# A change to a kernel

A Trainium2 kernel in Tile. Each change is traced through the code before it is run; then its result is given, and at the end why.

## The inputs

From the reference program:

~~~python
D_MODEL = 1024
BATCH = 1
SEQ = 1024
DEPTH = 1
HEAD_DIM = 64
GRID_W = 64
NA_HEADS = 8
NA_KH_MAX = 8
NA_KW = 16
NA_QCB = NA_KW
NA_SPAN = 2 * NA_KW
SW_HEADS = 8
SW_KV_HEADS = 2
SW_WINDOW = 128
SW_BLOCK = 128
T5_BUCKETS = 32
T5_MAX_DIST = 128
FFN_HIDDEN = -(-8 * D_MODEL // (3 * 256)) * 256
A_W = NA_HEADS * HEAD_DIM
B_QW = SW_HEADS * HEAD_DIM
B_KVW = SW_KV_HEADS * HEAD_DIM
IN_WIDTHS = [A_W, A_W, A_W, B_QW, B_KVW, B_KVW, D_MODEL, D_MODEL]
IN_WIDTH = sum(IN_WIDTHS)
IN_SPLITS = list(np.cumsum(IN_WIDTHS)[:-1])
RMS_EPS = 1e-6
NEG_INF = -1e30
kernel_name = "hybrid_natten_swa_gated_encoder_block"
_drawn_inputs = setup_inputs
def setup_inputs(seed: int = 0) -> dict:
    key = jax.random.key(seed)
    ks = jax.random.split(key, 18)
    f32 = jnp.float32
    def w(k, shape, fan_in):
        return jax.random.normal(k, shape, f32) * fan_in ** -0.5
    def gain(k, shape):
        return 1.0 + 0.05 * jax.random.normal(k, shape, f32)
    return {
        "x": jax.random.normal(ks[0], (BATCH, SEQ, D_MODEL), f32),
        "norm_mix": gain(ks[1], (DEPTH, D_MODEL)),
        "w_in": w(ks[2], (DEPTH, D_MODEL, IN_WIDTH), D_MODEL),
        "q_norm_a": gain(ks[3], (DEPTH, HEAD_DIM)),
        "k_norm_a": gain(ks[4], (DEPTH, HEAD_DIM)),
        "rpb_a": 0.1 * jax.random.normal(ks[5], (DEPTH, 2 * NA_KH_MAX - 1, 2 * NA_KW - 1, NA_HEADS), f32),
        "q_norm_b": gain(ks[6], (DEPTH, HEAD_DIM)),
        "k_norm_b": gain(ks[7], (DEPTH, HEAD_DIM)),
        "sink_b": 1.0 + 0.5 * jax.random.normal(ks[8], (DEPTH, SW_HEADS), f32),
        "t5_table": 0.1 * jax.random.normal(ks[9], (T5_BUCKETS, SW_HEADS), f32),
        "w_branch_a": w(ks[10], (DEPTH, A_W, D_MODEL), A_W),
        "w_branch_b": w(ks[11], (DEPTH, B_QW, D_MODEL), B_QW),
        "w_out": w(ks[12], (DEPTH, D_MODEL, D_MODEL), D_MODEL),
        "norm_ffn": gain(ks[13], (DEPTH, D_MODEL)),
        "w_gate": w(ks[14], (DEPTH, D_MODEL, FFN_HIDDEN), D_MODEL),
        "w_up": w(ks[15], (DEPTH, D_MODEL, FFN_HIDDEN), D_MODEL),
        "w_down": w(ks[16], (DEPTH, FFN_HIDDEN, D_MODEL), FFN_HIDDEN),
    }
def setup_inputs(seed=0):
    import zlib
    import numpy as np
    out = dict(_drawn_inputs(seed))
    spreads = {}
    factors = {'norm_mix': 5.489,
     'q_norm_a': 8.0,
     'k_norm_a': 8.0,
     'rpb_a': 6.878,
     'q_norm_b': 8.0,
     'k_norm_b': 8.0,
     'sink_b': 8.0,
     't5_table': 8.0,
     'norm_ffn': 6.508}
    for name, (base, spread) in spreads.items():
        noise = np.random.default_rng([zlib.crc32(name.encode()), seed]).standard_normal(out[name].shape)
        drawn = base * np.exp(spread * noise) if base else spread * noise
        out[name] = __import__('jax').numpy.asarray(drawn.astype(out[name].dtype))
    for name, factor in factors.items():
        out[name] = (out[name] * factor).astype(out[name].dtype)
    return out
~~~

## The kernel

This version passes the check below. Parts that the changes do not touch are left out, as marked.

~~~python
from contextlib import ExitStack
import numpy as np
import concourse.bass as bass
import concourse.tile as tile
from concourse import mybir
from concourse.masks import make_identity
from concourse._compat import with_exitstack
F32 = mybir.dt.float32
F32R = mybir.dt.float32r
AF = mybir.ActivationFunctionType
ALU = mybir.AluOpType
AX = mybir.AxisListType
T = 1024
D = 1024
FFN = 2816
HD = 64
NEG = -1e30
EPS = 1e-6
@with_exitstack
def block_kernel(ctx, tc, x, xt, small, w_in, rpb, t5, w_ba, w_bb, w_out, w_gate, w_up, w_down,
                 onehot, swmask, namask, out):
    nc = tc.nc
    P = 128
    cst = ctx.enter_context(tc.tile_pool(name="cst", bufs=1))
    big = ctx.enter_context(tc.tile_pool(name="big", bufs=1))
    wp = ctx.enter_context(tc.tile_pool(name="wp", bufs=1))
    psp = ctx.enter_context(tc.tile_pool(name="psp", bufs=1, space=bass.MemoryType.PSUM))
    drp = ctx.enter_context(tc.tile_pool(name="drp", bufs=1, space=bass.MemoryType.DRAM))
    ctx.enter_context(tc.manual_schedule(engines={mybir.EngineType.PE}))
    BANKS = {"pj": 3, "s": 2, "t": 2, "o": 1}
    RING = ("pj", "pj", "s", "s", "t", "t", "pj", "o")
    def bank(tag, name):
        return psp.tile([P, 512], F32, tag=tag, name=name, bufs=BANKS[tag])
    def f(ap):
        return ap.bitcast(F32)
    def split(hi, lo, src, eng=None):
        nc.scalar.copy(hi, src)
        (eng or nc.vector).tensor_tensor(lo, src, f(hi), ALU.subtract)
    NWU = 8
    def w_hi(name):
        return wp.tile([P, 512], F32R, tag="whi", name=name + "h", bufs=NWU)
    def w_lo(name):
        return wp.tile([P, 512], F32R, tag="wlo", name=name + "l", bufs=NWU)
    def w_stage(name):
        return wp.tile([P, 1024], F32, tag="wst", name=name + "s", bufs=2)
    def slot_u(nm, dt=F32):
        return big.tile([P, T], dt, tag="U", name=nm, bufs=8)
    def slot_v(nm, dt=F32):
        return big.tile([P, T], dt, tag="V", name=nm, bufs=8)
    def feature_tiles(nm):
        return (big.tile([P, 8, T], F32R, tag="Lh", name=nm + "h", bufs=1),
                big.tile([P, 8, T], F32R, tag="Ll", name=nm + "l", bufs=1))
    def half_cols(h):
        return slice(h * 512, h * 512 + 512)
    def tok(t):
        return slice(t * P, (t + 1) * P)
    ident = cst.tile([P, P], F32, name="ident")
    make_identity(nc, ident)
    mhalf = cst.tile([P, 8], F32, name="mhalf")
    nc.gpsimd.memset(mhalf, -0.5)
    cols = cst.tile([P, 28], F32, name="cols")
    gmix = cols[:, 0:8]
    gq = {"a": cols[:, 8:9], "b": cols[:, 10:11]}
    gk = {"a": cols[:, 9:10], "b": cols[:, 11:12]}
    nsink = cols[:, 12:20]
    gffn = cols[:, 20:28]
    def rsqrt_mean(dst, ss, n, width):
        nc.gpsimd.tensor_scalar(dst, ss, 1.0 / n, EPS, op0=ALU.mult, op1=ALU.add)
        nc.gpsimd.tensor_tensor(dst, dst, mhalf[:, :width], ALU.pow)
    hTh, hTl = feature_tiles("hT")
    xts = [(slot_u if i < 4 else slot_v)(f"x{i}") for i in range(8)]
    def load_x(i):
        nc.sync.dma_start(xts[i], x[tok(i), :])
    def norm_x(i):
        ss = cst.tile([P, 2], F32, tag="ss", name=f"ssm{i}", bufs=2)
        rs = cst.tile([P, 1], F32, tag="rs", name=f"rsm{i}", bufs=2)
        junk = slot_u(f"junk{i}")
        if i == 0:
            a, b = half_cols(0), half_cols(1)
            nc.scalar.activation(junk[:, a], xts[i][:, a], AF.Square, accum_out=ss[:, 0:1])
            nc.vector.tensor_tensor_reduce(junk[:, b], xts[i][:, b], xts[i][:, b], 1.0, 0.0,
                                           ALU.mult, ALU.add, ss[:, 1:2])
            nc.gpsimd.tensor_tensor(rs, ss[:, 0:1], ss[:, 1:2], ALU.add)
            rsqrt_mean(rs, rs, D, 1)
        else:
            nc.scalar.activation(junk, xts[i], AF.Square, accum_out=ss[:, 0:1])
            rsqrt_mean(rs, ss[:, 0:1], D, 1)
        nc.vector.tensor_scalar_mul(xts[i], xts[i], rs)
    def put_features(k, c, tp):
        nc.scalar.activation(hTh[:, k, c], tp, AF.Copy, scale=gmix[:, k:k + 1])
        nc.vector.scalar_tensor_tensor(hTl[:, k, c], tp, gmix[:, k:k + 1], f(hTh[:, k, c]),
                                       op0=ALU.mult, op1=ALU.subtract)
    def load_small():
        nc.sync.dma_start(cols, small)
        nc.vector.tensor_scalar_mul(nsink, nsink, -1.0)
        for b in "ab":
            nc.vector.tensor_scalar_mul(gq[b], gq[b], HD ** -0.5)
    def features(p):
        tps = [bank("st"[b // 2], f"tp{p}_{b}") for b in range(4)]
        for j in range(2):
            for k in range(8):
                nc.tensor.transpose(tps[k % 4][:, tok(2 * (k // 4) + j)], xts[2 * p + j][:, tok(k)], ident)
        for k in range(8):
            put_features(k, slice(p * 256, p * 256 + 256), tps[k % 4][:, (k // 4) * 256:(k // 4) * 256 + 256])
    warm = cst.tile([P, 1], F32, name="warm")
    nc.scalar.activation(warm, mhalf[:, 0:1], AF.Exp)
    load_x(0)
    load_x(1)
    load_small()
    o_dram = drp.tile([8 * P, T], F32, name="o_dram")
    swe = drp.tile([8, 512], F32, name="swe")
    nae = drp.tile([64, 744], F32, name="nae")
    vnat = drp.tile([2 * T, HD], F32, name="vnat")
    order = [("na", 0), ("sw", 0), ("na", 1), ("sw", 1), ("na", 2), ("na", 3)]
    def group_columns(kind, idx):
        if kind == "na":
            return ((128 * idx, 128), (512 + 128 * idx, 128), (1024 + 128 * idx, 128)), 2, 2
        return ((1536 + 256 * idx, 256), (2048 + 64 * idx, 64), (2176 + 64 * idx, 64)), 4, 1
    class GroupWeights:
        def __init__(self, gi, spare=()):
            self.gi, self.spare = gi, spare
            self.ranges = group_columns(*order[gi])[0]
            self.st, self.his, self.los = [], [], []
        def load(self, u):
            st = (self.spare[u - 2] if self.spare and u > 1 else w_stage(f"wg{self.gi}_{u}"))[:, :768]
            st = st.rearrange("p (k c) -> p k c", k=2)
            c0 = 0
            for off, w in self.ranges:
                nc.sync.dma_start(st[:, :, c0:c0 + w],
                                  w_in[0, u * 256:(u + 1) * 256, off:off + w].rearrange("(k p) c -> p k c", p=P))
                c0 += w
            self.st.append(st)
        def split(self, k):
            hi, lo = w_hi(f"wg{self.gi}_{k}"), w_lo(f"wg{self.gi}_{k}")
            split(hi[:, :384], lo[:, :384], self.st[k // 2][:, k % 2, :], nc.gpsimd if k % 2 and self.gi > 1 else nc.vector)
            self.his.append(hi)
            self.los.append(lo)
        def all(self):
            for u in range(4):
                self.load(u)
                self.split(2 * u)
                self.split(2 * u + 1)
            return self
    groups = {}
    ready = set()
    att = {}
    def pop(pending):
        if pending:
            pending.pop(0)()
            if len(pending) == 1:
                pending.pop(0)()
    def projection(gi, weights, pending, after=None):
        kind, idx = order[gi]
        ap = att["pool"]
        b = "a" if kind == "na" else "b"
        _, nq, nk = group_columns(kind, idx)
        nh, nqk = nq + nk, (nq + nk) * HD
        his, los = weights.his, weights.los
# ... lines 159 to 161 left out
        k1 = [slot_v(f"k1{gi}_{j}", F32R) for j in range(nk)]
        k2 = [slot_v(f"k2{gi}_{j}", F32R) for j in range(nk)]
        groups[gi] = (q, k1, k2, v)
        qns, late_v = [], []
        def layout(s0):
            sw = kind == "sw"
            def spot(tp, rows, j):
                return tp[rows, :].rearrange("p (r s c) -> p s r c", s=4, r=16)[:, j] if sw else tp[rows, tok(j)]
            def rows16(z):
                return z.rearrange("p (r x) -> p r x", r=16) if sw else z
            def put(z, rows):
                if not sw:
                    return z[rows, s0 * P:(s0 + 4) * P]
                return z[rows, :].rearrange("p (r h x) -> p r h x", r=16, h=2)[:, :, s0 // 4, :]
            def put_both(z, own, oth, src, g):
                nc.scalar.activation(put(z, own), rows16(src), AF.Copy, scale=g)
                nc.vector.scalar_tensor_tensor(put(z, oth), rows16(src), g, f(put(z, own)),
                                               op0=ALU.mult, op1=ALU.subtract)
            def pair(p_):
                tq = bank("pj", f"tq{gi}_{s0}_{p_}")
                for j in range(4):
                    nc.tensor.transpose(spot(tq, slice(0, P), j), qns[s0 + j][:, tok(p_)], ident)
                for e in range(2):
                    own, oth = slice(e * HD, e * HD + HD), slice(HD - e * HD, 2 * HD - e * HD)
                    put_both(q[2 * p_ + e], own, oth, tq[own, :], gq[b][own, :])
            def keys():
                tk = bank("pj" if gi else "o", f"tk{gi}_{s0}")
                for j in range(4):
                    nc.tensor.transpose(spot(tk, slice(0, nk * HD), j), qns[s0 + j][:, nq * HD:nqk], ident)
                for e in range(nk):
                    own, oth = slice(e * HD, e * HD + HD), slice(HD - e * HD, 2 * HD - e * HD)
                    put_both(k1[e], own, oth, tk[own, :], gk[b][own, :])
                    for c in ([slice(0, T)] if s0 and kind == "sw" else
                              [slice(s0 * P, s0 * P + 512)] if kind == "na" else []):
                        nc.sync.dma_start(f(k2[e][oth, c]), f(k1[e][own, c]))
                        nc.sync.dma_start(f(k2[e][own, c]), f(k1[e][oth, c]))
            def done():
                if s0 == 4:
                    if late_v:
                        split(v[0][:, :, 0, :], v[0][:, :, 1, :], late_v.pop())
                    ready.add(gi)
            return [keys] + [lambda p_=p_: pair(p_) for p_ in range(nq // 2)] + [done]
        for t in range(8):
            ps = bank("pj", f"pj{gi}_{t}")
            for k in range(8):
                lh, ll = hTh[:, k, tok(t)], hTl[:, k, tok(t)]
                nc.tensor.matmul(ps[:, :384], lh, his[k][:, :384], start=(k == 0), stop=False)
                nc.tensor.matmul(ps[:, :384], lh, los[k][:, :384], start=False, stop=False)
                nc.tensor.matmul(ps[:, :384], ll, his[k][:, :384], start=False, stop=(k == 7))
                if (t % 4, k) in ((0, 6), (1, 3), (2, 1)):
                    pop(pending)
                if after and t == 6 and k in (3, 7):
                    after.load(k // 4)
                if after and t == 7 and k:
                    after.split(k - 1)
                    if k in (2, 4):
                        after.load(k // 2 + 1)
                yield 0.489
            ss = ap.tile([P, 8], F32, tag="ss", name=f"ss{gi}_{t}", bufs=2)
            qn = ap.tile([P, 320], F32, tag="qn", name=f"qn{gi}_{t}", bufs=5)
            nc.scalar.activation(qn[:, :nqk], ps[:, :nqk], AF.Square)
            nc.vector.tensor_reduce(ss[:, :nh], qn[:, :nqk].rearrange("p (h e) -> p h e", e=HD),
                                    axis=AX.X, op=ALU.add)
            rsqrt_mean(ss[:, :nh], ss[:, :nh], HD, nh)
            if kind == "na":
                for j in range(nk):
                    split(v[j][:, t, 0, :], v[j][:, t, 1, :], ps[:, nqk + j * HD:nqk + j * HD + HD])
            else:
                vs = ap.tile([P, HD], F32, tag="vs", name=f"vs{gi}_{t}", bufs=2)
                nc.scalar.copy(vs, ps[:, nqk:384])
                dst = vnat[idx * T + t * 8:idx * T + t * 8 + 1, :]
                nc.sync.dma_start(bass.AP(dst.tensor, dst.offset, [[64 * HD, 16], [HD, 8], [1, HD]]), vs)
                if t == 7:
                    vr = slot_v(f"vr{gi}")[:, :512].rearrange("p (b e) -> p b e", e=HD)
                    nc.sync.dma_start(vr, vnat[idx * T:(idx + 1) * T, :].rearrange("(b p) e -> p b e", p=P))
                    late_v.append(vr)
            nc.vector.tensor_mul(qn[:, :nqk].rearrange("p (h e) -> p h e", e=HD),
                                 ps[:, :nqk].rearrange("p (h e) -> p h e", e=HD),
                                 ss[:, :nh].unsqueeze(2).to_broadcast([P, nh, HD]))
            qns.append(qn)
            if after and t == 7:
                after.split(7)
            if t % 4 == 3:
                pending += layout(t - 3)
    def load_units(nm, src, n):
        st = w_stage(nm).rearrange("p (k c) -> p k c", c=P)
        nc.sync.dma_start(st[:, :n, :], src.rearrange("(k p) c -> p k c", p=P))
        blocks = []
        for u in range(n // 4):
            hi, lo = w_hi(f"{nm}_{u}"), w_lo(f"{nm}_{u}")
            split(hi, lo, st[:, 4 * u:4 * u + 4, :].rearrange("p k c -> p (k c)"))
            blocks += [(hi[:, tok(kk)], lo[:, tok(kk)]) for kk in range(4)]
        return blocks
    def product(ps, blocks, mh, ml, c):
        n = len(blocks)
        for k, (wh, wl) in enumerate(blocks):
            nc.tensor.matmul(ps, wh, mh[k][:, c], start=(k == 0), stop=False)
            nc.tensor.matmul(ps, wh, ml[k][:, c], start=False, stop=False)
            nc.tensor.matmul(ps, wl, mh[k][:, c], start=False, stop=(k == n - 1))
            yield 0.648
    def run(gen):
        for _ in gen:
            pass
    hTh_k, hTl_k = [hTh[:, k] for k in range(8)], [hTl[:, k] for k in range(8)]
    def gate_weights(br, d):
        off = (2304, 3328)[br] + d * P
        return load_units(f"wg{br}{d}", w_in[0, :, off:off + P], 8)
    early = {}
    o_rows = {}
    def load_o(r):
        o_rows[r] = slot_u(f"oTh{r}", F32R), slot_v(f"oTl{r}", F32R)
        st = w_stage(f"ol{r}")
        nc.sync.dma_start(st, o_dram[tok(r), :])
        split(*o_rows[r], st)
    def filler(pending):
        for gi in range(1, len(order)):
            for i, cost in enumerate(projection(gi, weights[gi], pending, weights.get(gi + 1))):
                if gi == len(order) - 1 and i == 58:
                    wg = gate_weights(1, 0)
                yield cost
        for d, br in ((0, 1), (1, 1), (0, 0)):
            wg_next = None
            for half in range(2):
                if half and br:
                    wg_next = gate_weights(*((0, 0) if d else (1, 1)))
                pg = early[d, br, half] = bank("pj", f"pg{d}_{br}_{half}")
                for k, cost in enumerate(product(pg, wg, hTh_k, hTl_k, half_cols(half))):
                    if (half, k) in ((0, 6), (1, 3), (2, 1)):
                        pop(pending)
                    yield cost
                if br:
                    raw = wp.tile([P, 512], F32, tag=("whi", "wlo")[half], name=f"graw{d}_{half}", bufs=NWU)
                    (nc.vector.tensor_copy if half else nc.scalar.copy)(raw, pg)
                    early[d, br, half] = raw
            wg = wg_next
    pending = []
    w0_stage = [slot_u("wst2"), slot_u("wst3")]
    weights = {gi: GroupWeights(gi, w0_stage if gi == 0 else ()) for gi in range(len(order))}
    norm_x(0)
    norm_x(1)
    idle = bank("o", "idle")
    for i in range(26):
        nc.tensor.transpose(idle[:, tok(i % 4)], ident, ident)
    features(0)
    for u in range(2):
        weights[0].load(u)
    load_x(2)
    for u in range(2, 4):
        weights[0].load(u)
    for k in range(8):
        weights[0].split(k)
    for i in range(3, 8):
        load_x(i)
    with tc.tile_pool(name="at", bufs=1) as ap:
        att["pool"] = ap
        first = projection(0, weights[0], pending, weights[1])
        for i, _ in enumerate(first):
            if i in (7, 23, 39):
                norm_x((i + 9) // 8)
                norm_x((i + 17) // 8)
            if i in (13, 28, 44):
                features((i + 4) // 16)
            if i == 30:
                for h in range(8):
                    src = rpb[h:h + 1, :, :]
                    nc.sync.dma_start(nae[8 * h:8 * h + 8, :].rearrange("p (a b) -> p a b", b=24),
                                      bass.AP(src.tensor, src.offset, [[1, 8], [31, 31], [1, 24]]))
        anti = ap.tile([P, P], F32, name="anti")
        nc.gpsimd.memset(anti, 0.0)
        nc.gpsimd.affine_select(out=anti, in_=anti, compare_op=ALU.not_equal, fill=1.0,
                                base=-(P - 1), pattern=[[1, P]], channel_multiplier=1)
        def window_table():
            oh = ap.tile([P, 512], F32, tag="bias", name="oh", bufs=2)
            swm = ap.tile([P, 512], F32, tag="bias", name="swm", bufs=2)
            t5s = ap.tile([P, 8], F32, name="t5s")
            nc.scalar.dma_start(oh[:32, :], onehot)
            nc.scalar.dma_start(swm[:8, :], swmask)
            nc.scalar.dma_start(t5s[:32, :], t5)
            pe = bank("t", "pswe")
            nc.tensor.matmul(pe[:8, :], t5s[:32, :8], oh[:32, :], start=True, stop=True)
            nc.vector.tensor_add(swm[:8, :], pe[:8, :], swm[:8, :])
            nc.sync.dma_start(swe, swm[:8, :])
        window_table()
        def bias_table(kind, h):
            raw = ap.tile([P, 384], F32, tag="braw", name=f"br{kind}{h}", bufs=1)
            if kind == "na":
                src, steps = nae[8 * h:8 * h + 1, 0:384], [[24, 16], [744, 8], [1, 384]]
            else:
                src, steps = swe[h:h + 1, 0:384], [[1, P], [1, 384]]
            nc.sync.dma_start(raw, bass.AP(src.tensor, src.offset, steps))
            bt = ap.tile([P, 768], F32, tag="bias", name=f"b{kind}{h}", bufs=2)
            if kind == "na":
                nc.sync.dma_start(bt, namask)
            pb = bank("t", f"pb{kind}{h}")
            nc.tensor.matmul(pb[:, :384], anti, raw, start=True, stop=True)
            if kind == "sw":
                nc.vector.tensor_copy(bt[:, :384], pb[:, :384])
                return lambda qb: bt[:, 128:384] if qb == 0 else (bt[:, 0:256] if qb == 7 else bt[:, 0:384])
            v = pb[:, :384].rearrange("p (a d b) -> p d a b", a=16, d=3)
            for o in (0, 384):
                nc.vector.tensor_add(
                    bt[:, o:o + 384].rearrange("p (d a b) -> p d a b", d=3, a=16), v,
                    bt[:, o:o + 384].rearrange("p (d a b) -> p d a b", d=3, a=16))
            return lambda qb: bt[:, 512:768] if qb == 0 else (bt[:, 384:640] if qb == 7 else bt[:, 0:384])
        heads = []
        for gi, (kind, idx) in enumerate(order):
# ... lines 368 to 371 left out
        def scores(hd, qb):
# ... lines 373 to 381 left out
            E = ap.tile([P, 388], F32, tag="E", name="E" + nm_, bufs=5)
            nm = ap.tile([P, 2], F32, tag="nm", name="nm" + nm_, bufs=5)
            sw = hd["kind"] == "sw"
            sk = nsink[:, hd["h"]:hd["h"] + 1]
            nc.vector.tensor_tensor_reduce(E[:, :n], s[:, :n], hd["bias"](qb), -1.0, sk if sw else 1e30,
                                           ALU.add, ALU.min, nm[:, 0:1])
# ... lines 388 to 395 left out
        def flip(hd, kb):
            q0, q1 = max(0, kb - 1), min(7, kb + 1)
            n = (q1 - q0 + 1) * P
            nm_ = f"{hd['gi']}_{hd['hl']}_{kb}"
            tp = bank("t", "tp" + nm_)
            for j, qq in enumerate(range(q0, q1 + 1)):
                ko = (kb - max(0, qq - 1)) * P
                nc.tensor.transpose(tp[:, tok(j)], hd["E"][qq][:, ko:ko + P], ident)
            ph = ap.tile([P, 384], F32R, tag="ph", name="ph" + nm_, bufs=4)
            pl = ap.tile([P, 384], F32R, tag="pl", name="pl" + nm_, bufs=4)
            split(ph[:, :n], pl[:, :n], tp[:, :n])
            hd["P"][kb] = (ph, pl)
        def store_half(hd, half):
            gi, e = hd["gi"], hd["hl"] % 2
            pair = (gi, hd["hl"] // 2)
            if pair not in of_tiles:
                of_tiles[pair] = ap.tile([P, T], F32, tag="of", name=f"of{gi}_{hd['hl']}", bufs=1)
            of = of_tiles[pair]
            own, oth = slice(e * HD, e * HD + HD), slice(HD - e * HD, 2 * HD - e * HD)
            O = hd["O"][half]
            if hd["kind"] == "na":
                dst, sh = of[own, half_cols(half)], lambda z: z
            else:
                dst = of[own, :].rearrange("p (s r c) -> p r s c", r=16, s=8)[:, 8 * half:8 * half + 8]
                sh = lambda z: z.rearrange("p (r s c) -> p r s c", r=8, s=8)
            nc.scalar.copy(dst, sh(O[oth, :]))
            nc.vector.tensor_add(dst, sh(O[own, :]), dst)
            if e == 1 and half == 1:
                row = ((0 if hd["kind"] == "na" else 4) + hd["h"] // 2) * P
                nc.sync.dma_start(o_dram[row:row + P, :], of)
# ... lines 426 to 444 left out
        done_chunks = [0.0, 0]
        def fill(target):
            done_chunks[0] = max(done_chunks[0], target)
            while done_chunks[1] < done_chunks[0]:
                if next(fill_it, None) is None:
                    done_chunks[1] = 1 << 30
                done_chunks[1] += 1
        steps = [(hd, qb) for hd in heads for qb in range(8)]
        n = len(steps)
        blocks = [(hd, kb) for hd in heads for kb in range(8)]
        LT, LP = 3, 5
# ... lines 456 to 460 left out
        for gi, (kind, _) in enumerate(order):
# ... lines 462 to 487 left out
    ypool = yp.enter_context(tc.tile_pool(name="yp", bufs=1))
    yT = ypool.tile([P, 8, T], F32, name="yT")
    sgs = {}
    def load_branch(d, br):
        return load_units(f"wb{br}{d}", (w_ba, w_bb)[br][0, :, tok(d)], 4)
    def gate(d, br):
        done = (d, br, 0) in early
        wg = None if done else gate_weights(br, d)
        for half in range(2):
            if not done:
                pg = bank(("pj", "s")[1 - br], f"pg{d}_{br}_{half}")
                run(product(pg, wg, hTh_k, hTl_k, half_cols(half)))
            else:
                pg = early[d, br, half]
            sg = ypool.tile([P, 512], F32, tag="sg", name=f"sg{d}_{br}_{half}", bufs=3)
            nc.scalar.activation(sg, pg, AF.Sigmoid)
            sgs[d, br, half] = sg
    def branch(d, br, halves=(0, 1)):
        if (d, br) not in branch_weights:
            branch_weights[d, br] = load_branch(d, br)
        wbr = branch_weights[d, br]
        oh_, ol_ = ([o_rows[4 * br + j][z] for j in range(4)] for z in range(2))
        for half in halves:
            c = half_cols(half)
            pb = bank("s" if (d, br) == (1, 1) else ("t", "t", "o", "pj")[2 - 2 * br + half], f"pb{d}_{br}_{half}")
            run(product(pb, wbr, oh_, ol_, c))
            sg = sgs.pop((d, br, half))
            if br == 1:
                nc.vector.tensor_mul(yT[:, d, c], pb, sg)
            else:
                nc.vector.tensor_mul(sg, pb, sg)
                nc.gpsimd.tensor_add(yT[:, d, c], yT[:, d, c], sg)
# ... lines 520 to 530 left out
        for br in (1, 0):
# ... lines 532 to 536 left out
        for half in range(2) if d == 7 else ((0, 1),):
# ... lines 538 to 543 left out
    x1_dram = drp.tile([D, T], F32, name="x1_dram")
    u_dram = drp.tile([77 * P, 512], F32, name="u_dram")
    x1 = [slot_v(f"x1_{m}") for m in range(8)]
    for m in range(8):
        nc.scalar.dma_start(x1[m], xt[tok(m), :])
    yh_k, yl_k = [yh[:, k] for k in range(8)], [yl[:, k] for k in range(8)]
    hp = ctx.enter_context(tc.tile_pool(name="hp", bufs=1))
    ones = hp.tile([P, P], F32, name="ones")
    nc.gpsimd.memset(ones, 1.0)
    rsb = [hp.tile([P, 512], F32, name=f"rsb{h}") for h in range(2)]
    LO, HI = half_cols(0), half_cols(1)
    sums = []
    def scratch(nm):
        return hp.tile([P, 512], F32, tag="S", name=nm, bufs=8)
    def scratch2(nm):
        return hp.tile([P, 1024], F32, tag="e4", name=nm, bufs=6)
    def w_stage2(nm):
        return hp.tile([P, 1024], F32, tag="wf", name=nm, bufs=2)
    def halves(z):
        return z[:, LO], z[:, HI]
    def ffn_norm(half, ss):
        for j in range(4):
            nc.tensor.matmul(ss[:, j:j + 1], sums[half][:, tok(j)], ones[:, 0:1], start=True, stop=True)
        rs = hp.tile([P, 4], F32, tag="rs", name=f"rs{half}", bufs=2)
        nc.vector.tensor_scalar(rs, ss[:, 0:4], 1.0 / D, EPS, op0=ALU.mult, op1=ALU.add)
        nc.gpsimd.tensor_tensor(rs, rs, mhalf[:, 0:4], ALU.pow)
        dg = scratch(f"dg{half}")
        for j in range(4):
            nc.vector.tensor_scalar_mul(dg[:, tok(j)], ident, rs[:, j:j + 1])
        return dg
    def spread_norm(half, dg, rb):
        for j in range(4):
            nc.tensor.matmul(rb[:, tok(j)], ones, dg[:, tok(j)], start=True, stop=True)
        nc.scalar.copy(rsb[half], rb)
# ... lines 578 to 580 left out
    def token_sums(j):
        b11, b12 = halves(x1[j])
        b21, b22 = halves(x1[j + 4])
        ta, tb = scratch2(f"ta{j}"), scratch2(f"tb{j}")
        t1, t2 = halves(ta)
        t3, t4 = halves(tb)
        nc.vector.tensor_tensor(t1, b12, b11, ALU.subtract)
        nc.vector.tensor_tensor(t2, b22, t1, ALU.subtract)
        nc.vector.tensor_tensor(t3, b22, b12, ALU.subtract)
        nc.vector.tensor_tensor(t4, b21, t2, ALU.subtract)
        return {6: t2, 7: t3, 5: t1, 3: b22, 4: t4}
# ... lines 592 to 594 left out
    for half in range(2):
# ... lines 596 to 621 left out
    fh = big.tile([P, 8, T], F32R, tag="Lh", name="mvh", bufs=1)
    fl = big.tile([P, 8, T], F32R, tag="Ll", name="mvl", bufs=1)
# ... lines 624 to 628 left out
    NF = FFN // P
    ORDER = (1, 5, 6, 2, 7, 3, 4)
# ... lines 631 to 635 left out
    class Seven:
        def __init__(self, nm, a, n):
# ... lines 638 to 646 left out
            self.src = {1: a11, 2: a12, 3: s[4], 4: a22, 5: s[1], 6: s[2], 7: s[3]}
        def weights(self, p):
            hi, lo = w_hi(f"{self.nm}_{p}"), w_lo(f"{self.nm}_{p}")
            split(*(z[:, :self.n * P].rearrange("p (j c) -> p j c", c=P) for z in (hi, lo)), self.src[p])
            return hi, lo
# ... lines 652 to 663 left out
    def gate_up(i):
        st, st2 = w_stage(f"wg{i}_"), w_stage2(f"wu{i}_")
        for t, w in ((st, w_gate), (st2, w_up)):
            nc.sync.dma_start(t.rearrange("p (k c) -> p k c", c=P),
                              w[0, :, tok(i)].rearrange("(k p) c -> p k c", p=P))
        return Seven(f"f{i}", [[z.rearrange("p (j c) -> p j c", c=P) for z in halves(t)] for t in (st, st2)], 4)
    def gated(dst, src, half):
        nc.vector.tensor_mul(dst, src, rsb[half])
        nc.scalar.activation(dst, dst, AF.Silu)
        nc.vector.tensor_mul(dst, dst, rsb[half])
# ... lines 674 to 710 left out
    def in_turn(*gens):
        gens = list(gens)
        while gens:
            gens = [g for g in gens if next(g, gens) is not gens]
# ... lines 715 to 757 left out
def _shape_constants():
# ... lines 759 to 763 left out
    onehot = np.zeros((32, 512), np.float32)
    onehot[bucket, i] = 1.0
    swmask = np.zeros((8, 512), np.float32)
# ... lines 767 to 771 left out
    tiles = []
    for s, edge in ((3, False), (3, True)):
        win = np.clip(8 * s + c - 8, 0, 48)
        for d in (-1, 0, 1):
            col = 8 * (s + d) + c
            ok = rows_ok & (((col[None, :] >= win[:, None]) & (col[None, :] < win[:, None] + 16)) | edge)
            tiles.append(np.where(ok, 0.0, NEG).astype(np.float32))
    return onehot, swmask, np.ascontiguousarray(np.concatenate(tiles, axis=1))
_INS = ["x", "xt", "small", "w_in", "rpb_a", "t5_table", "w_branch_a", "w_branch_b", "w_out",
        "w_gate", "w_up", "w_down"]
def _small(inputs):
    parts = [np.asarray(inputs["norm_mix"])[0].reshape(8, 128).T]
    for name in ("q_norm_a", "k_norm_a", "q_norm_b", "k_norm_b"):
        parts.append(np.tile(np.asarray(inputs[name])[0], 2)[:, None])
    parts.append(np.broadcast_to(np.asarray(inputs["sink_b"]), (128, 8)))
    parts.append(np.asarray(inputs["norm_ffn"])[0].reshape(8, 128).T)
    return np.concatenate(parts, axis=1)
def kernel(**inputs):
# ... lines 790 to 793 left out
    def add(name, a):
        a = np.ascontiguousarray(a)
        arrays[f"in_{name}_dram"] = a
        args.append(nc.dram_tensor(f"in_{name}_dram", a.shape, mybir.dt.from_np(a.dtype), kind="ExternalInput").ap())
    for name in _INS:
        a = _small(inputs) if name == "small" else np.asarray(inputs["x" if name == "xt" else name])
        if name in ("x", "xt"):
            a = a[0].reshape(16, 8, 8, D).transpose(1, 0, 2, 3).reshape(T, D)
        if name == "xt":
            a = a.T
        if name == "rpb_a":
            padded = np.zeros((8, 31, 31), a.dtype)
            padded[:, 8:23, :] = a[0].transpose(2, 0, 1)
            a = padded
# ... lines 808 to 810 left out
    args.append(nc.dram_tensor("out_0_dram", (D, T), F32, kind="ExternalOutput").ap())
# ... lines 812 to 817 left out
~~~

## The check

Each version is built for the chip and then run in the instruction-level simulator with its race detector on. The run must end, and the outputs must be finite and agree with the reference within bounds. A version can fail by a data race, a semaphore race, a deadlock, NaN or inf, wrong values, a read of memory that it has not written, or a refusal by the build. The simulator fills memory that was never written with NaN and refuses most reads of bytes that still belong to an earlier tile. Tile gives a tile its slot at its first write; tiles of one tag take their slots in the order in which the code first writes them, while other ready work may be reordered; a deadlock over slots is found when the kernel is built.

## Change 1, to the kernel above

~~~diff
--- before.py
+++ after.py
@@ -17,7 +17,7 @@
 NEG = -1e30
 EPS = 1e-6
 @with_exitstack
-def block_kernel(ctx, tc, x, xt, small, w_in, rpb, t5, w_ba, w_bb, w_out, w_gate, w_up, w_down,
+def block_kernel(ctx, tc, xt, small, w_in, rpb, t5, w_ba, w_bb, w_out, w_gate, w_up, w_down,
                  onehot, swmask, namask, out):
     nc = tc.nc
     P = 128
@@ -67,46 +67,53 @@
     def rsqrt_mean(dst, ss, n, width):
         nc.gpsimd.tensor_scalar(dst, ss, 1.0 / n, EPS, op0=ALU.mult, op1=ALU.add)
         nc.gpsimd.tensor_tensor(dst, dst, mhalf[:, :width], ALU.pow)
+    ones = cst.tile([P, P], F32, name="ones")
+    nc.gpsimd.memset(ones, 1.0)
     hTh, hTl = feature_tiles("hT")
-    xts = [(slot_u if i < 4 else slot_v)(f"x{i}") for i in range(8)]
-    def load_x(i):
-        nc.sync.dma_start(xts[i], x[tok(i), :])
-    def norm_x(i):
-        ss = cst.tile([P, 2], F32, tag="ss", name=f"ssm{i}", bufs=2)
-        rs = cst.tile([P, 1], F32, tag="rs", name=f"rsm{i}", bufs=2)
-        junk = slot_u(f"junk{i}")
-        if i == 0:
-            a, b = half_cols(0), half_cols(1)
-            nc.scalar.activation(junk[:, a], xts[i][:, a], AF.Square, accum_out=ss[:, 0:1])
-            nc.vector.tensor_tensor_reduce(junk[:, b], xts[i][:, b], xts[i][:, b], 1.0, 0.0,
-                                           ALU.mult, ALU.add, ss[:, 1:2])
-            nc.gpsimd.tensor_tensor(rs, ss[:, 0:1], ss[:, 1:2], ALU.add)
-            rsqrt_mean(rs, rs, D, 1)
+    xts = [[(slot_v if c else slot_u)(f"x{c}_{j}").rearrange("p (k t) -> p k t", k=2) for j in range(4)]
+           for c in range(2)]
+    both_squares = slot_v("squares")
+    rows_rs = cst.tile([P, 8], F32, name="rows_rs")
+    rows_eps = cst.tile([P, 8], F32, name="rows_eps")
+    wide_rs = [cst.tile([P, 512], F32, name=f"wide_rs{c}") for c in range(2)]
+    def load_x(c, j, kk=None):
+        r = slice(256 * j, 256 * j + 256) if kk is None else tok(2 * j + kk)
+        dst = xts[c][j] if kk is None else xts[c][j][:, kk:kk + 1, :]
+        nc.sync.dma_start(dst, xt[r, half_cols(c)].rearrange("(k p) t -> p k t", p=P))
+    def feature(k, c):
+        x, s = xts[c][k // 2][:, k % 2, :], half_cols(c)
+        nc.scalar.activation(hTh[:, k, s], x, AF.Copy, scale=gmix[:, k:k + 1])
+        nc.vector.scalar_tensor_tensor(hTl[:, k, s], x, gmix[:, k:k + 1], f(hTh[:, k, s]),
+                                       op0=ALU.mult, op1=ALU.subtract)
+        if k == 0:
+            nc.scalar.activation(both_squares[:, s], x, AF.Square)
         else:
-            nc.scalar.activation(junk, xts[i], AF.Square, accum_out=ss[:, 0:1])
-            rsqrt_mean(rs, ss[:, 0:1], D, 1)
-        nc.vector.tensor_scalar_mul(xts[i], xts[i], rs)
-    def put_features(k, c, tp):
-        nc.scalar.activation(hTh[:, k, c], tp, AF.Copy, scale=gmix[:, k:k + 1])
-        nc.vector.scalar_tensor_tensor(hTl[:, k, c], tp, gmix[:, k:k + 1], f(hTh[:, k, c]),
-                                       op0=ALU.mult, op1=ALU.subtract)
+            if k % 2:
+                feature.junk = slot_u(f"junk{c}_{k}")
+            sq = feature.junk[:, half_cols(k % 2)]
+            nc.scalar.activation(sq, x, AF.Square)
+            nc.vector.tensor_add(both_squares[:, s], both_squares[:, s], sq)
+    def row_norm(c, ps):
+        d = slice(4 * c, 4 * c + 4)
+        for j in range(4):
+            nc.tensor.matmul(ps[:, j:j + 1], both_squares[:, tok(4 * c + j)], ones[:, 0:1], start=True, stop=True,
+                             skip_group_check=True)
+        nc.vector.tensor_scalar(rows_rs[:, d], ps, 1.0 / D, EPS, op0=ALU.mult, op1=ALU.add)
+        nc.vector.tensor_scalar(rows_eps[:, d], rows_rs[:, d], EPS, 1.0, op0=ALU.mult, op1=ALU.mult)
+        nc.gpsimd.tensor_tensor(rows_rs[:, d], rows_rs[:, d], mhalf[:, 0:4], ALU.pow)
+    def wide_norm(c, ps):
+        nc.tensor.matmul(ps, ones, both_squares[:, half_cols(c)], start=True, stop=True)
+        nc.vector.tensor_scalar(wide_rs[c], ps, 1.0 / D, EPS, op0=ALU.mult, op1=ALU.add)
+        nc.gpsimd.tensor_tensor(wide_rs[c], wide_rs[c], mhalf[:, 0:1].to_broadcast([P, 512]), ALU.pow)
     def load_small():
-        nc.sync.dma_start(cols, small)
+        nc.scalar.dma_start(cols, small)
         nc.vector.tensor_scalar_mul(nsink, nsink, -1.0)
         for b in "ab":
             nc.vector.tensor_scalar_mul(gq[b], gq[b], HD ** -0.5)
-    def features(p):
-        tps = [bank("st"[b // 2], f"tp{p}_{b}") for b in range(4)]
-        for j in range(2):
-            for k in range(8):
-                nc.tensor.transpose(tps[k % 4][:, tok(2 * (k // 4) + j)], xts[2 * p + j][:, tok(k)], ident)
-        for k in range(8):
-            put_features(k, slice(p * 256, p * 256 + 256), tps[k % 4][:, (k // 4) * 256:(k // 4) * 256 + 256])
     warm = cst.tile([P, 1], F32, name="warm")
     nc.scalar.activation(warm, mhalf[:, 0:1], AF.Exp)
-    load_x(0)
-    load_x(1)
     load_small()
+    load_x(0, 0, 0)
     o_dram = drp.tile([8 * P, T], F32, name="o_dram")
     swe = drp.tile([8, 512], F32, name="swe")
     nae = drp.tile([64, 744], F32, name="nae")
@@ -165,6 +172,17 @@
         qns, late_v = [], []
         def layout(s0):
             sw = kind == "sw"
+            def rev_put(z, own, oth, src, g):
+                if sw:
+                    def to(z, rows):
+                        return z[rows, :].rearrange("p (b r h x) -> p b r h x", b=8, r=2, h=2)[:, :, :, 1 - s0 // 4, :]
+                    src = src.rearrange("p (b r x) -> p b r x", b=8, r=2)[:, :, ::-1, ::-1]
+                else:
+                    def to(z, rows):
+                        return z[rows, s0 * P:(s0 + 4) * P].rearrange("p (b x) -> p b x", b=4)
+                    src = src.rearrange("p (b x) -> p b x", b=4)[:, :, ::-1]
+                nc.scalar.activation(to(z, own), src, AF.Copy, scale=g)
+                nc.vector.scalar_tensor_tensor(to(z, oth), src, g, f(to(z, own)), op0=ALU.mult, op1=ALU.subtract)
             def spot(tp, rows, j):
                 return tp[rows, :].rearrange("p (r s c) -> p s r c", s=4, r=16)[:, j] if sw else tp[rows, tok(j)]
             def rows16(z):
@@ -183,7 +201,7 @@
                     nc.tensor.transpose(spot(tq, slice(0, P), j), qns[s0 + j][:, tok(p_)], ident)
                 for e in range(2):
                     own, oth = slice(e * HD, e * HD + HD), slice(HD - e * HD, 2 * HD - e * HD)
-                    put_both(q[2 * p_ + e], own, oth, tq[own, :], gq[b][own, :])
+                    rev_put(q[2 * p_ + e], own, oth, tq[own, :], gq[b][own, :])
             def keys():
                 tk = bank("pj" if gi else "o", f"tk{gi}_{s0}")
                 for j in range(4):
@@ -201,34 +219,29 @@
                         split(v[0][:, :, 0, :], v[0][:, :, 1, :], late_v.pop())
                     ready.add(gi)
             return [keys] + [lambda p_=p_: pair(p_) for p_ in range(nq // 2)] + [done]
-        for t in range(8):
-            ps = bank("pj", f"pj{gi}_{t}")
-            for k in range(8):
-                lh, ll = hTh[:, k, tok(t)], hTl[:, k, tok(t)]
-                nc.tensor.matmul(ps[:, :384], lh, his[k][:, :384], start=(k == 0), stop=False)
-                nc.tensor.matmul(ps[:, :384], lh, los[k][:, :384], start=False, stop=False)
-                nc.tensor.matmul(ps[:, :384], ll, his[k][:, :384], start=False, stop=(k == 7))
-                if (t % 4, k) in ((0, 6), (1, 3), (2, 1)):
-                    pop(pending)
-                if after and t == 6 and k in (3, 7):
-                    after.load(k // 4)
-                if after and t == 7 and k:
-                    after.split(k - 1)
-                    if k in (2, 4):
-                        after.load(k // 2 + 1)
-                yield 0.489
+        def multiply(ps, t, k):
+            lh, ll = hTh[:, k, tok(t)], hTl[:, k, tok(t)]
+            nc.tensor.matmul(ps[:, :384], lh, his[k][:, :384], start=(k == 0), stop=False)
+            nc.tensor.matmul(ps[:, :384], lh, los[k][:, :384], start=False, stop=False)
+            nc.tensor.matmul(ps[:, :384], ll, his[k][:, :384], start=False, stop=(k == 7))
+        def finish(ps, t):
+            rs, eps = rows_rs[:, t:t + 1], rows_eps[:, t:t + 1]
             ss = ap.tile([P, 8], F32, tag="ss", name=f"ss{gi}_{t}", bufs=2)
             qn = ap.tile([P, 320], F32, tag="qn", name=f"qn{gi}_{t}", bufs=5)
             nc.scalar.activation(qn[:, :nqk], ps[:, :nqk], AF.Square)
             nc.vector.tensor_reduce(ss[:, :nh], qn[:, :nqk].rearrange("p (h e) -> p h e", e=HD),
                                     axis=AX.X, op=ALU.add)
-            rsqrt_mean(ss[:, :nh], ss[:, :nh], HD, nh)
+            nc.gpsimd.tensor_scalar(ss[:, :nh], ss[:, :nh], 1.0 / HD, eps, op0=ALU.mult, op1=ALU.add)
+            nc.gpsimd.tensor_tensor(ss[:, :nh], ss[:, :nh], mhalf[:, :nh], ALU.pow)
             if kind == "na":
                 for j in range(nk):
-                    split(v[j][:, t, 0, :], v[j][:, t, 1, :], ps[:, nqk + j * HD:nqk + j * HD + HD])
+                    src = ps[:, nqk + j * HD:nqk + j * HD + HD]
+                    nc.scalar.activation(v[j][:, t, 0, :], src, AF.Copy, scale=rs)
+                    nc.vector.scalar_tensor_tensor(v[j][:, t, 1, :], src, rs, f(v[j][:, t, 0, :]),
+                                                   op0=ALU.mult, op1=ALU.subtract)
             else:
                 vs = ap.tile([P, HD], F32, tag="vs", name=f"vs{gi}_{t}", bufs=2)
-                nc.scalar.copy(vs, ps[:, nqk:384])
+                nc.scalar.activation(vs, ps[:, nqk:384], AF.Copy, scale=rs)
                 dst = vnat[idx * T + t * 8:idx * T + t * 8 + 1, :]
                 nc.sync.dma_start(bass.AP(dst.tensor, dst.offset, [[64 * HD, 16], [HD, 8], [1, HD]]), vs)
                 if t == 7:
@@ -239,10 +252,52 @@
                                  ps[:, :nqk].rearrange("p (h e) -> p h e", e=HD),
                                  ss[:, :nh].unsqueeze(2).to_broadcast([P, nh, HD]))
             qns.append(qn)
+            return layout(t - 3) if t % 4 == 3 else []
+        if gi == 0:
+            late = None
+            for c in range(2):
+                banks = [bank(*z) for z in ((("pj", "pj0_0"), ("pj", "pj0_1"), ("pj", "pj0_2"), ("o", "pj0_3")),
+                                            (("s", "pj0_4"), ("s", "pj0_5"), ("t", "pj0_6"), ("t", "pj0_7")))[c]]
+                for k in range(8):
+                    for j in range(4):
+                        multiply(banks[j], 4 * c + j, k)
+                        yield 0.489
+                        if late and k * 4 + j == 2:
+                            row_norm(0, late[0][:, 384:388])
+                            for t, ps in enumerate(late):
+                                pending += finish(ps, t)
+                        if late and (k, j) in ((4, 0), (5, 1), (6, 2)):
+                            pop(pending)
+                    if c:
+                        if k in (4, 5, 6, 7):
+                            after.load(k - 4)
+                            after.split(k - 4)
+                late = banks
+            for k in range(4, 8):
+                after.split(k)
+            first_end.append(lambda: [pending.extend(finish(ps, 4 + j)) for j, ps in enumerate(late)])
+            first_end.append(late)
+            return
+        for t in range(8):
+            ps = bank("pj", f"pj{gi}_{t}")
+            for k in range(8):
+                multiply(ps, t, k)
+                if (t % 4, k) in ((0, 6), (1, 3), (2, 1)):
+                    pop(pending)
+                if after and t == 6 and k in (3, 7):
+                    after.load(k // 4)
+                if after and t == 7 and k:
+                    after.split(k - 1)
+                    if k in (2, 4):
+                        after.load(k // 2 + 1)
+                if gi == 1 and t == 0 and k == 0:
+                    row_norm(1, first_end[1][0][:, 384:388])
+                    first_end[0]()
+                yield 0.489
+            pending += finish(ps, t)
             if after and t == 7:
                 after.split(7)
-            if t % 4 == 3:
-                pending += layout(t - 3)
+    first_end = []
     def load_units(nm, src, n):
         st = w_stage(nm).rearrange("p (k c) -> p k c", c=P)
         nc.sync.dma_start(st[:, :n, :], src.rearrange("(k p) c -> p k c", p=P))
@@ -266,7 +321,7 @@
     def gate_weights(br, d):
         off = (2304, 3328)[br] + d * P
         return load_units(f"wg{br}{d}", w_in[0, :, off:off + P], 8)
-    early = {}
+    early, scaled = {}, set()
     o_rows = {}
     def load_o(r):
         o_rows[r] = slot_u(f"oTh{r}", F32R), slot_v(f"oTl{r}", F32R)
@@ -279,6 +334,9 @@
                 if gi == len(order) - 1 and i == 58:
                     wg = gate_weights(1, 0)
                 yield cost
+        for c in range(2):
+            wide_norm(c, bank("pj", f"wide{c}"))
+            yield 0.9
         for d, br in ((0, 1), (1, 1), (0, 0)):
             wg_next = None
             for half in range(2):
@@ -291,45 +349,39 @@
                     yield cost
                 if br:
                     raw = wp.tile([P, 512], F32, tag=("whi", "wlo")[half], name=f"graw{d}_{half}", bufs=NWU)
-                    (nc.vector.tensor_copy if half else nc.scalar.copy)(raw, pg)
+                    nc.vector.tensor_mul(raw, pg, wide_rs[half])
                     early[d, br, half] = raw
+                    scaled.add((d, br, half))
             wg = wg_next
     pending = []
     w0_stage = [slot_u("wst2"), slot_u("wst3")]
     weights = {gi: GroupWeights(gi, w0_stage if gi == 0 else ()) for gi in range(len(order))}
-    norm_x(0)
-    norm_x(1)
     idle = bank("o", "idle")
     for i in range(26):
         nc.tensor.transpose(idle[:, tok(i % 4)], ident, ident)
-    features(0)
-    for u in range(2):
-        weights[0].load(u)
-    load_x(2)
-    for u in range(2, 4):
-        weights[0].load(u)
+    weights[0].load(0)
+    load_x(0, 0, 1)
+    load_x(0, 1)
+    weights[0].load(1)
+    load_x(0, 2)
+    weights[0].load(2)
+    load_x(0, 3)
+    weights[0].load(3)
+    for j in range(4):
+        load_x(1, j)
     for k in range(8):
         weights[0].split(k)
-    for i in range(3, 8):
-        load_x(i)
+        feature(k, 0)
+    for k in range(8):
+        feature(k, 1)
     with tc.tile_pool(name="at", bufs=1) as ap:
         att["pool"] = ap
-        first = projection(0, weights[0], pending, weights[1])
-        for i, _ in enumerate(first):
-            if i in (7, 23, 39):
-                norm_x((i + 9) // 8)
-                norm_x((i + 17) // 8)
-            if i in (13, 28, 44):
-                features((i + 4) // 16)
+        for i, _ in enumerate(projection(0, weights[0], pending, weights[1])):
             if i == 30:
                 for h in range(8):
                     src = rpb[h:h + 1, :, :]
                     nc.sync.dma_start(nae[8 * h:8 * h + 8, :].rearrange("p (a b) -> p a b", b=24),
                                       bass.AP(src.tensor, src.offset, [[1, 8], [31, 31], [1, 24]]))
-        anti = ap.tile([P, P], F32, name="anti")
-        nc.gpsimd.memset(anti, 0.0)
-        nc.gpsimd.affine_select(out=anti, in_=anti, compare_op=ALU.not_equal, fill=1.0,
-                                base=-(P - 1), pattern=[[1, P]], channel_multiplier=1)
         def window_table():
             oh = ap.tile([P, 512], F32, tag="bias", name="oh", bufs=2)
             swm = ap.tile([P, 512], F32, tag="bias", name="swm", bufs=2)
@@ -343,21 +395,16 @@
             nc.sync.dma_start(swe, swm[:8, :])
         window_table()
         def bias_table(kind, h):
+            bt = ap.tile([P, 768], F32, tag="bias", name=f"b{kind}{h}", bufs=2)
+            if kind == "sw":
+                src = swe[h:h + 1, 0:384]
+                nc.sync.dma_start(bt[:, :384], bass.AP(src.tensor, src.offset, [[1, P], [1, 384]]))
+                return lambda qb: bt[:, 128:384] if qb == 0 else (bt[:, 0:256] if qb == 7 else bt[:, 0:384])
             raw = ap.tile([P, 384], F32, tag="braw", name=f"br{kind}{h}", bufs=1)
-            if kind == "na":
-                src, steps = nae[8 * h:8 * h + 1, 0:384], [[24, 16], [744, 8], [1, 384]]
-            else:
-                src, steps = swe[h:h + 1, 0:384], [[1, P], [1, 384]]
-            nc.sync.dma_start(raw, bass.AP(src.tensor, src.offset, steps))
-            bt = ap.tile([P, 768], F32, tag="bias", name=f"b{kind}{h}", bufs=2)
-            if kind == "na":
-                nc.sync.dma_start(bt, namask)
-            pb = bank("t", f"pb{kind}{h}")
-            nc.tensor.matmul(pb[:, :384], anti, raw, start=True, stop=True)
-            if kind == "sw":
-                nc.vector.tensor_copy(bt[:, :384], pb[:, :384])
-                return lambda qb: bt[:, 128:384] if qb == 0 else (bt[:, 0:256] if qb == 7 else bt[:, 0:384])
-            v = pb[:, :384].rearrange("p (a d b) -> p d a b", a=16, d=3)
+            src = nae[8 * h:8 * h + 1, 0:384]
+            nc.sync.dma_start(raw, bass.AP(src.tensor, src.offset, [[24, 16], [744, 8], [1, 384]]))
+            nc.sync.dma_start(bt, namask)
+            v = raw.rearrange("p (a d b) -> p d a b", a=16, d=3)
             for o in (0, 384):
                 nc.vector.tensor_add(
                     bt[:, o:o + 384].rearrange("p (d a b) -> p d a b", d=3, a=16), v,
@@ -403,7 +450,8 @@
                 nc.tensor.transpose(tp[:, tok(j)], hd["E"][qq][:, ko:ko + P], ident)
             ph = ap.tile([P, 384], F32R, tag="ph", name="ph" + nm_, bufs=4)
             pl = ap.tile([P, 384], F32R, tag="pl", name="pl" + nm_, bufs=4)
-            split(ph[:, :n], pl[:, :n], tp[:, :n])
+            split(*(z[:, :n].rearrange("p (j i) -> p j i", i=P) for z in (ph, pl)),
+                  tp[:, :n].rearrange("p (j i) -> p j i", i=P)[:, :, ::-1])
             hd["P"][kb] = (ph, pl)
         def store_half(hd, half):
             gi, e = hd["gi"], hd["hl"] % 2
@@ -500,7 +548,11 @@
             else:
                 pg = early[d, br, half]
             sg = ypool.tile([P, 512], F32, tag="sg", name=f"sg{d}_{br}_{half}", bufs=3)
-            nc.scalar.activation(sg, pg, AF.Sigmoid)
+            if (d, br, half) in scaled:
+                nc.scalar.activation(sg, pg, AF.Sigmoid)
+            else:
+                nc.vector.tensor_mul(sg, pg, wide_rs[half])
+                nc.scalar.activation(sg, sg, AF.Sigmoid)
             sgs[d, br, half] = sg
     def branch(d, br, halves=(0, 1)):
         if (d, br) not in branch_weights:
@@ -548,9 +600,7 @@
         nc.scalar.dma_start(x1[m], xt[tok(m), :])
     yh_k, yl_k = [yh[:, k] for k in range(8)], [yl[:, k] for k in range(8)]
     hp = ctx.enter_context(tc.tile_pool(name="hp", bufs=1))
-    ones = hp.tile([P, P], F32, name="ones")
-    nc.gpsimd.memset(ones, 1.0)
-    rsb = [hp.tile([P, 512], F32, name=f"rsb{h}") for h in range(2)]
+    rsb = wide_rs
     LO, HI = half_cols(0), half_cols(1)
     sums = []
     def scratch(nm):
@@ -776,8 +826,8 @@
             col = 8 * (s + d) + c
             ok = rows_ok & (((col[None, :] >= win[:, None]) & (col[None, :] < win[:, None] + 16)) | edge)
             tiles.append(np.where(ok, 0.0, NEG).astype(np.float32))
-    return onehot, swmask, np.ascontiguousarray(np.concatenate(tiles, axis=1))
-_INS = ["x", "xt", "small", "w_in", "rpb_a", "t5_table", "w_branch_a", "w_branch_b", "w_out",
+    return onehot, swmask, np.ascontiguousarray(np.concatenate(tiles, axis=1)[::-1])
+_INS = ["xt", "small", "w_in", "rpb_a", "t5_table", "w_branch_a", "w_branch_b", "w_out",
         "w_gate", "w_up", "w_down"]
 def _small(inputs):
     parts = [np.asarray(inputs["norm_mix"])[0].reshape(8, 128).T]
@@ -797,10 +847,8 @@
         args.append(nc.dram_tensor(f"in_{name}_dram", a.shape, mybir.dt.from_np(a.dtype), kind="ExternalInput").ap())
     for name in _INS:
         a = _small(inputs) if name == "small" else np.asarray(inputs["x" if name == "xt" else name])
-        if name in ("x", "xt"):
-            a = a[0].reshape(16, 8, 8, D).transpose(1, 0, 2, 3).reshape(T, D)
         if name == "xt":
-            a = a.T
+            a = a[0].reshape(16, 8, 8, D).transpose(1, 0, 2, 3).reshape(T, D).T
         if name == "rpb_a":
             padded = np.zeros((8, 31, 31), a.dtype)
             padded[:, 8:23, :] = a[0].transpose(2, 0, 1)
~~~

### Trace

1. The hunks, in diff order.
 - `x` leaves the argument list and `_INS`. `xt` now feeds both the features and the later `x1`.
 - `ones`, `rows_rs`, `rows_eps` and two `wide_rs` tiles are added to `cst`, and `both_squares` takes a V slot. `xts` becomes 4 U and 4 V tiles of shape [128, 2, 512]. `feature`, `row_norm` and `wide_norm` replace `norm_x`, `features` and `put_features`.
 - `load_small` moves its DMA to the scalar queue.
 - `rev_put` reverses q inside each 128-token block.
 - `projection` gets `multiply` and `finish`. Group 0 runs two quads of banks: pj, pj, pj, o, then s, s, t, t. The finish of its second quad is deferred through `first_end` into group 1.
 - `filler` gains two `wide_norm` calls, and the early gates are scaled by `wide_rs`.
 - The preamble loads are reordered. `anti` and the table flips disappear, `namask` is reversed on the host, and `flip` reads `tp` with `::-1`.
 - `gate` scales by `wide_rs`, and `rsb = wide_rs`.

2. Feature buffers. For c=0, `junk0_1` is created at k=1 and written in half 1. At k=2, `feature.junk` is still `junk0_1`, written in half 0. At k=7, `junk0_7` is created. Each half is written by `AF.Square` before `tensor_add` reads it, and `both_squares[:, s]` is written at k=0 first. U holds four x0 tiles, two `wst` tiles and two junks, which makes 8. `junk0_5` then needs the slot of an x0 tile or of `junk0_1`, both already finished by k=2. This closes.

3. The norm arithmetic. With u the unscaled product, the wanted value is u / sqrt(mean(u²) + EPS / rs²), and 1/rs² equals mean(x²) + EPS. `rows_eps` is EPS times `rows_rs`, computed before the `pow`. `finish` passes `eps` as a [P, 1] scalar per token and scales v by `rs`. The values agree.

4. Does the reversal stay consistent? For sw, a position is r·64 + h·32 + x. `rev_put` writes h = `1 - s0 // 4` and reads src with `[:, :, ::-1, ::-1]`, which is a full reverse of 128 positions. For na, each x is reversed inside b. Score row p is then token 127−p, the same row that `anti` used to move bias onto, so `raw` and `swe` may be used unflipped, with `[::-1]` on `namask`. `flip` undoes it when reading columns. The printed parts agree; the inside of `scores` is partly left out.

5. Does `row_norm(0, late[0][:, 384:388])` harm `pj0_0`? It runs at c=1, k=0, j=2, after every c=0 matmul has been issued with its stop. The Trainium skill's PSUM page says that a starting matmul clears bits over the bank, not data, so columns 0:384 keep their sums, and nothing accumulates there again. Columns 384:388 are written before `tensor_scalar` reads them.

6. Pending for group 0. `finish` at t=3 appends keys, one pair and done. The pop at (4,0) takes keys. The pop at (5,1) takes the pair and then done, since one item remains. The pop at (6,2) finds nothing. `first_end` adds the second layout at group 1, t=0, k=0, and it is popped from (0,6) onward. The order is sound.

7. Bank lifetimes. `BANKS` gives "t" 2 slots. First writes of tag "t" run: `pj0_6`, `pj0_7` (c=1, k=0), then the next "t" tile in code order. After the group-0 loop the code calls `window_table()`, which has `pe = bank("t", "pswe")` and `nc.tensor.matmul(pe[:8, :], ...)`. That is the third "t" tile, so its matmul needs the slot of `pj0_6` or of `pj0_7` to be released.

8. Who reads `pj0_6` last? `finish(ps, 6)`: its Square, its v split and `nc.vector.tensor_mul(qn..., ps..., ss...)`. These are traced only by `first_end[0]()`, in group 1 at t=0, k=0, from `filler`. The driver `fill` is defined after `window_table()`, and its first `next(fill_it)` comes later still. So at `window_table()` the last readers of both "t" banks are not yet issued.

9. Can those readers run ahead of the `pswe` matmul, since other engines may be reordered? Their ss needs `eps = rows_eps[:, 6:7]`, and the v split needs `rs = rows_rs[:, 6:7]`. Columns 4:8 of both are written only by `row_norm(1, first_end[1][0][:, 384:388])`, whose four `nc.tensor.matmul` instructions are issued after group 1's first `multiply`. So the release of `pj0_6` depends on TensorE instructions issued after `pswe`.

10. Can TensorE run `row_norm(1)` first? The kernel enters `tc.manual_schedule(engines={mybir.EngineType.PE})`, which by its wording fixes PE in written order. The Trainium skill's TensorE page also says that matmuls start and complete in program order. The chain is: `pswe` matmul waits for release of `pj0_6`; release waits for `finish(…, 6)`; that waits for `rows_eps[:, 4:8]`; that waits for the `row_norm(1)` matmuls, which stand behind `pswe` on PE. `pj0_7` has the same chain. In the earlier version "t" held `tp{p}_2` and `tp{p}_3`, whose `put_features` readers depended on no later PE work. The cycle is closed.

11. Remaining places. `both_squares` is read by `wide_norm` after group 5, so it keeps a V slot through attention. The V count needs the unseen lines of `projection`, so it cannot be formed. `wide_rs` as `rsb` is written by `wide_norm`, read by the gates, then rewritten by `spread_norm`; Tile orders these by tile history. `nc.gpsimd` touches only SBUF in the new lines.

12. Weighing. The arithmetic, the reversal and the bank-bit use hold on the printed lines. The cycle over the two "t" slots does not depend on timing: it follows from the written PE order and from the data dependence through `rows_eps`. It would be met at the build, before any value exists. The residual doubt is whether the builder keeps PE strictly in written order. The forecast is a deadlock.

Verdict before the run: it deadlocks (chance of passing: 10 in 100).

### Result

The version deadlocked.

~~~text
DeadlockException: Deadlock detected!
Tile bna0_610 (needed by I-613, InstDMACopy from kernel.py::406) is waiting for a slot of tag 'bias' of pool 'at' (bufs=2); all of that tag's slots are held by oh_600, swm_601.
Tile brna1_848 (needed by I-849, InstDMACopy from kernel.py::405) is waiting for a slot of tag 'braw' of pool 'at' (bufs=1); all of that tag's slots are held by brna0_611.
Tile pswe_606 (needed by I-607, InstMatmult from kernel.py::393) is waiting for a slot of tag 't' of pool 'psp' (bufs=2); all of that tag's slots are held by pj0_6_381, pj0_7_382.
Tile wg2_0h_1133 (needed by I-1135, InstTensorCopy from kernel.py::37) is waiting for a slot of tag 'whi' of pool 'wp' (bufs=8); all of that tag's slots are held by wg1_0h_511, wg1_1h_540, wg1_2h_560, wg1_3h_580, wg1_4h_584, wg1_5h_588, wg1_6h_592, wg1_7h_596.
Tile wg2_2s_1144 (needed by I-1145, InstDMACopy from kernel.py::136) is waiting for a slot of tag 'wst' of pool 'wp' (bufs=2); all of that tag's slots are held by wg2_0s_1068, wg2_1s_1095.
If the tiles on a line above must be live at the same time, raise bufs= for their tag or give some of them another tag.
  line 860, in kernel: with tile.TileContext(nc, schedule_with_timeline_sim=True) as tc:
~~~

## Trying a fix

Steps 7 to 10 found this: the message's `pswe_606` line names `pj0_6_381` and `pj0_7_382` as holders of both "t" slots. The `bias`, `braw`, `whi` and `wst` lines queue behind that stall. `pswe` needs a bank whose readers precede it; "pj" holds `pj0_0` to `pj0_2`, already finished.

~~~diff
--- before.py
+++ after.py
@@ -390,5 +390,5 @@
             nc.scalar.dma_start(swm[:8, :], swmask)
             nc.scalar.dma_start(t5s[:32, :], t5)
-            pe = bank("t", "pswe")
+            pe = bank("pj", "pswe")
             nc.tensor.matmul(pe[:8, :], t5s[:32, :8], oh[:32, :], start=True, stop=True)
             nc.vector.tensor_add(swm[:8, :], pe[:8, :], swm[:8, :])
~~~

The "pj" order becomes `pj0_0`, `pj0_1`, `pj0_2`, `tq0_0_0`, `pswe`, `pj1_0`. `pswe` takes the slot of `pj0_1`, whose readers need only `row_norm(0)`, written earlier, so PE can reach `row_norm(1)` and free "s" and "t". The risks are a first score written before group 1's start, the V slot held by `both_squares`, and SBUF space; left-out lines decide these. Passing is the likelier outcome. Chance of passing: 72 in 100.

The patched version passed the check.

The pass confirms that `pswe` was the one blocked slot behind all the lines of the message. The bank change alone cures the fault, in simulation; the patched version was not run on a chip. It gives up no part of the change, but `pswe` now shares the three "pj" slots with the projections. The forecast's risks over left-out lines did not appear. No other printed place needs mending.

## Why change 1 failed

A slot of a tag is free only when every use of the tile that holds it is over. If all slots of the tag are held, each by a tile with a reader that needs a TensorE instruction written behind the one that asks for a slot, and PE keeps written order, no schedule exists. The rule rests on the `bufs` count, on `tc.manual_schedule(engines={mybir.EngineType.PE})` and on the message. Before the change, `finish` did not exist and every projection bank's readers were traced within its own group.

On a chip. The build stops while the instructions are being ordered, so no program exists and nothing reaches a chip.

The trace in hindsight. Steps 7 to 10 decided it.

Step 4 rested partly on left-out lines of `scores`, and step 11 left the V count open. The patched version keeps the reversal, the `row_norm` arithmetic of step 3 and `both_squares` in V until `wide_norm` after group 5, so the pass settles those in simulation. Step 12's doubt whether PE is kept strictly in written order is answered by the deadlock.

To carry over. When a consumer of a tile from a tagged pool is deferred past other code, list every later first write of the same tag written before that consumer. Where the tag has no other slot that can come free for such a write, check whether the consumer needs work that stands behind that write on an engine kept in written order, or that itself waits for that write.
